# Transformer block: attention and recurrent mixing, merge, then gated feed-forward

A Trainium2 kernel in Tile, and a series of changes to it. Each change is traced through the code, then its result is given.

The kernel streams most weight chunks by DMA on the SP queue into `raw` tiles. Activation copies such a chunk into a high F32R part, DVE subtracts to get the low part, and `mm3` accumulates three PE products per block in PSUM. Many of the products take sums of matrix blocks as operands; the sums for `w_ffn_out` are formed early on DVE and kept in DRAM as `out_kept`, to be loaded again as the `t12`, `t3b` and `t4` chunks. `weights` prefetches chunks a set number ahead, and rotating slots such as the seven `whl` slots of `wp` and `out_room` limit how many are live. Tracked dependencies and slot releases order the engines, and in the attention and output sections `tc.manual_schedule` fixes the order of the named engines to the written one.

## The kernel

This version passes the check below. Parts that the changes do not touch are left out, as marked.

~~~python
from contextlib import ExitStack
import concourse.bass as bass
import concourse.tile as tile
from concourse import mybir
from concourse._compat import with_exitstack
from concourse.masks import make_identity
F32 = mybir.dt.float32
F32R = mybir.dt.float32r
AF = mybir.ActivationFunctionType
ALU = mybir.AluOpType
PSUM = bass.MemoryType.PSUM
P = 128
D = 1024
S = 512
KT = D // P
NT = S // P
HEADS = 16
HD = 64
DFF = 2816
FT = DFF // P
MAXREL = 128
EPS = 1e-6
NEG = -1e30
GELU_C = 0.7978845608028654
GELU_A = 0.044715
C_Q, C_K, C_V, C_XR, C_GR, C_GA, C_GB = (i * D for i in range(7))
V_CW, V_CB, V_BR, V_BI, V_LAM, V_BM, V_GF = 0, 32, 40, 48, 56, 64, 80
NV = 88
CW = 256
N_PLAIN = 3
PAIR_TILES = 2 * (11 - N_PLAIN) - (4 - (N_PLAIN - 1))
@with_exitstack
def block_kernel(ctx: ExitStack, tc: tile.TileContext, x, norm_mix_g, w_in, b_merge, rel_table,
# ... lines 34 to 37 left out
    def pool_of(name, bufs=1, side="left"):
        return tc.tile_pool(name=name, bufs=bufs, side=side, reuse_waits="tile")
    def opened(name, bufs=1, side="left"):
        st = ExitStack()
        return st, st.enter_context(pool_of(name, bufs, side))
    top = ctx.enter_context(pool_of("top", 1, "right"))
    top.tile([P, 120], F32, name="top_fill")
    cp = ctx.enter_context(pool_of("cp"))
    cp.tile([P, 8], F32, name="cp_fill")
# ... lines 47 to 54 left out
    ps = ctx.enter_context(tc.tile_pool(name="ps", bufs=2, space=PSUM))
    dr = ctx.enter_context(tc.tile_pool(name="dr", bufs=1, space=bass.MemoryType.DRAM))
    def f(ap):
        return ap.bitcast(F32)
    def mm_tile(name, tag="mm"):
        return ps.tile([P, S], F32, tag=tag, bufs=4 if tag == "mm" else 2, name=name)
    def mm3(o, sh, sl, mh, ml, start, stop, parts=False):
        pe.matmul(o, sh, mh, start=start, stop=False, skip_group_check=parts)
        pe.matmul(o, sh, ml, start=False, stop=False, skip_group_check=parts)
        pe.matmul(o, sl, mh, start=False, stop=stop, skip_group_check=parts)
    def split(hi, lo, src):
        act.activation(hi, src, AF.Copy)
        dve.tensor_sub(lo, src, f(hi))
    def split_pair(o, src):
        split(o[:, 0], o[:, 1], src)
    def cols(src, col, width=CW):
        return (src, col, width)
    chunks = []
    index = {}
    def plan(name, *parts, rows=0, kts=KT):
        index[name] = len(chunks)
        chunks.append((name, parts, rows, kts))
# ... lines 77 to 82 left out
    def plan_qk(pr):
        plan(f"qk{pr}", cols(w_in, C_Q + pr * P, P), cols(w_in, C_K + pr * P, P))
# ... lines 85 to 107 left out
    def plan_out(cc, i):
        plan(f"fo{cc}_{i}", cols(w_ffn_out, cc * S, S), rows=2 * i * P, kts=2)
    def plan_block(kind, i):
        plan(f"{kind}_{i}", rows=2 * i * P)
# ... lines 112 to 115 left out
    for i in paired:
        plan_block("t12", i)
    for kind in ("t3b", "t4"):
        for i in paired:
            plan_block(kind, i)
    for i in plain[-2:]:
        plan_out(1, i)
    made = []
    whole, every = slice(0, CW), slice(0, S)
    raws = {}
    extra = {}
    def load(name, k):
        _, parts, rows, kts = chunks[index[name]]
        wide = sum(width for *_, width in parts)
        n = min(4 * CW // wide, kts - k)
        at = rows + k * P
        raw = wp.tile([P, n, wide], F32, tag="raw", bufs=3, name=f"raw_{name}_{k}")
        to = 0
        for src, col, width in parts:
            sp.dma_start(out=raw[:, :, to:to + width],
                         in_=src[at:at + n * P, col:col + width].rearrange("(k p) e -> p k e", p=P))
            to += width
        raws[name, k] = raw
    barrier = ["o_w11"]
    spare = [None]
    out_count = [0]
    out_room = [None]
    def out_home(name):
        n = out_count[0] = out_count[0] + 1
        pl, bufs = (wp, 4) if n % 7 in (1, 2, 3, 4) else (out_room[0], 3)
        return pl.tile([P, 2, 2, S], F32R, tag="whl", bufs=bufs, name=f"whl_{name}")
    lows = []
    def high_first(hi, lo, src):
        act.activation(hi, src, AF.Copy)
        lows.append(lambda: dve.tensor_sub(lo, src, f(hi)))
    def low_parts(n=0):
        while len(lows) > n:
            lows.pop(0)()
    out_kept = {i: dr.tile([2, P, D], F32, name=f"out_t{i}") for i in paired}
    out_raw, t4_raw = {}, {}
    to_keep = list(paired)
    def out_blocks(pl=None, tags=("raw", "raw"), bufs=3):
        i = to_keep.pop(0)
        out_raw[i] = [(pl or wp).tile([P, 2, S], F32R, tag=tag, bufs=bufs, name=f"raw_out{i}_{n}")[:] for n, tag in enumerate(tags)]
        out_raw[i] = [f(raw) for raw in out_raw[i]]
        for n, raw in enumerate(out_raw[i]):
            at = (2 * i + n) * P
            sp.dma_start(out=raw, in_=w_ffn_out[at:at + P, :].rearrange("p (c n) -> p c n", c=2))
    def out_sums_kept():
        i = next(iter(out_raw))
        one, two = out_raw.pop(i)
        tc.keep_in_program_order(dve.tensor_sub(one[:, 1], one[:, 1], one[:, 0]))
        dve.tensor_sub(two[:, 1], two[:, 1], one[:, 1])
        dve.tensor_sub(one[:, 0], two[:, 1], one[:, 0])
        dve.tensor_sub(two[:, 0], two[:, 0], two[:, 1])
        for n, raw in enumerate((one, two)):
            sp.dma_start(out=out_kept[i][n], in_=raw.rearrange("p c n -> p (c n)"))
    def out_sums(name, rows):
        kind, i = name.split("_")
        i = int(i)
        if kind == "t4":
            hl = spare[0].tile([P, 2, S], F32R, tag="act", bufs=13, name=f"whl_{name}")
        else:
            hl = out_home(name)
        if kind == "t4":
            if i not in t4_raw:
                raw = wp.tile([P, 2, S], F32, tag="raw", bufs=3, name=f"raw_{name}")
                for n, i_ in enumerate(paired[i - paired[0]:][:2]):
                    sp.dma_start(out=raw[:, n], in_=out_kept[i_][1, :, 0:S])
                    t4_raw[i_] = raw[:, n]
            raw = t4_raw[i]
        else:
            raw = wp.tile([P, 2, S], F32, tag="raw", bufs=3, name=f"raw_{name}")
        if kind == "t12":
            sp.dma_start(out=raw[:], in_=out_kept[i][:, :, S:].rearrange("c p n -> p c n"))
        elif kind == "t3b":
            sp.dma_start(out=raw[:, 0], in_=out_kept[i][0, :, 0:S])
            sp.dma_start(out=raw[:, 1], in_=w_ffn_out[rows + P:rows + 2 * P, S:])
        else:
            low_parts()
            high_first(hl[:, 0], hl[:, 1], raw)
            return lambda part, k, at=every: hl[:, part, at]
        low_parts()
        high_first(hl[:, 0], hl[:, 1], raw[:])
        return lambda part, k, at=every: hl[:, part, k, at]
    v_t1, v_t2 = [], []
    def v_raw(kind, kh, half, u):
        raw = wp.tile([P, 2, S], F32, tag="raw", bufs=3, name=f"raw_v_{kind}_{kh}{half}{u}")
# ... lines 204 to 208 left out
    def v_weight_sums(u):
        b11, b12, b22 = v_raw("t", 0, 0, u), v_raw("t", 0, 1, u), v_raw("t", 1, 1, u)
        t1, t2 = (aw.tile([P, 2, S], F32, tag="v", bufs=4, name=f"v_t{n}_{u}")[:] for n in (1, 2))
# ... lines 212 to 215 left out
    def v_weights(kind):
        hl = [wp.tile([P, 2, 2, S], F32R, tag="whl", bufs=4, name=f"whl_v_{kind}_{u}") for u in range(2)]
# ... lines 218 to 231 left out
    kept_sums = {(w, n): dr.tile([2, P, D], F32, name=f"{w}_t{n}") for w, n in (("o", 1), ("o", 2), ("f", 1), ("f", 2), ("f", 3))}
    kept_parts = {(w, n): dr.tile([2, P, 2 * D], F32, name=f"{w}_hl{n}") for w, n in (("o", 3), ("o", 4), ("f", 4))}
    def kept_block(dst, w, kh, half, u):
        at = kh * S + u * CW
        sp.dma_start(out=dst, in_={"o": w_o, "f": w_ffn_in}[w][at:at + CW, half * S:half * S + S].rearrange("(k p) e -> p k e", p=P))
    def sums_kept(pl, w, u):
        tiles = [pl.tile([P, 2, S], F32R, tag=f"b{n}", name=f"{w}_b{n}_{u}")[:] for n in range(4)]
        b11, b12, b21, b22 = (f(b) for b in tiles)
        for n, b in enumerate((b11, b12, b21, b22)):
            kept_block(b, w, n // 2, n % 2, u)
        tc.keep_in_program_order(dve.tensor_sub(b12, b12, b11))
        dve.tensor_sub(b22, b22, b12)
        dve.tensor_sub(b11, b22, b11)
        dve.tensor_sub(b21, b21, b22)
        for n, b in ((1, b12), (2, b22), (3, b11)):
            if (w, n) in kept_sums:
                sp.dma_start(out=kept_sums[w, n][u], in_=b.rearrange("p k e -> p (k e)"))
        for n, hi, lo in ((3, tiles[1], tiles[0]), (4, tiles[3], tiles[2])):
            if (w, n) not in kept_parts:
                continue
            act.activation(hi, f(lo), AF.Copy)
            dve.tensor_sub(lo, f(lo), f(hi))
            for part, o in enumerate((hi, lo)):
                sp.dma_start(out=kept_parts[w, n][u][:, part * D:(part + 1) * D], in_=f(o).rearrange("p k e -> p (k e)"))
    o_room = []
    def kept_weights(w, kind):
        if (w, kind) == ("f", "t4"):
            hl = [[sums_room.tile([P, 2, S], F32R, tag=f"t{1 + u}{part}", bufs=1, name=f"whl_f_t4_{u}{part}") for part in range(2)]
# ... lines 260 to 267 left out
        hl = [pl.tile([P, 2, 2, S], F32R, tag="whl", bufs=bufs, name=f"whl_{w}_{kind}_{u}") for u in range(2)]
        for u in range(2):
# ... lines 270 to 272 left out
            raw = wp.tile([P, 2, S], F32, tag="raw", bufs=3, name=f"raw_{w}_{kind}_{u}")
# ... lines 274 to 280 left out
    def f_side(unit):
        return S if unit[2] != "2" else (DFF - 4 * S) // 2
    def f_raw(unit, kind, kh, side, u):
# ... lines 284 to 286 left out
        raw = pl.tile([P, 2, S], F32, tag="raw", bufs=bufs, name=f"raw_{unit}_{kind}_{kh}{side}{u}")
# ... lines 288 to 290 left out
    def f_sum(unit, n, u, a, b):
        t = f_sums[n, u] = sums_room.tile([P, 2, S], F32, tag=f"t{n}{u}", bufs=1, name=f"t{n}_{unit}_{u}")[:, :, 0:f_side(unit)]
        return dve.tensor_sub(t, a, b)
    def f_weights(unit, kind):
        hl = [wp.tile([P, 2, 2, S], F32R, tag="whl", bufs=4, name=f"whl_{unit}_{kind}_{u}")[:, :, :, 0:f_side(unit)]
# ... lines 296 to 319 left out
    def prefetch(n):
        while len(made) < min(n, len(chunks), index.get(barrier[0], len(chunks))):
# ... lines 322 to 337 left out
            for k in range(0, kts, step):
                n_ = min(step, kts - k)
                if name in extra:
                    hl = extra[name].tile([P, 2, n_, wide], F32R, tag="whl", bufs=4, name=f"whl_{name}_{k}")
                elif name[:2] == "fo":
                    hl = out_home(name)
                else:
                    hl = wp.tile([P, 2, n_, wide], F32R, tag="whl", bufs=4, name=f"whl_{name}_{k}")
# ... lines 346 to 351 left out
            made.append(lambda part, k, at, tiles=tiles, step=step: tiles[k // step][:, part, k % step, at])
    def weights(name, ahead=1):
        prefetch(index[name] + 1 + ahead)
        if index[name] + 1 == len(made):
            low_parts()
        return made[index[name]]
    def project(o, whl, c, xs, lo=0, hi=S):
        n = len(xs)
        for k in range(n):
# ... lines 361 to 363 left out
    xt = [nm.tile([P, D], F32, name=f"x{t}") for t in range(NT)]
    for t in range(2):
        sp.dma_start(out=xt[t][:], in_=x[t * P:(t + 1) * P, :])
    idle = tg_.tile([P, S], mybir.dt.bfloat16, tag="tg", name="idle")
    dve.memset(idle[:], 0.0)
    busy = ps.tile([P, S], F32, tag="mm", bufs=4, name="busy")
    for _ in range(16):
        pe.matmul(busy[:], idle[:, 0:P], idle[:], start=True, stop=True)
    gm_r = nm.tile([8, P], F32, name="gm_r")
    act.dma_start(out=gm_r[:], in_=norm_mix_g.rearrange("(t p) -> t p", p=P))
    ident = cp.tile([P, P], F32, name="ident")
    make_identity(nc, ident[:])
    eps_t = cp.tile([P, 1], F32, name="eps_t")
    dve.memset(eps_t[:], EPS)
    warm = cp.tile([P, 1], F32, name="warm")
# ... lines 379 to 384 left out
    wrg_raw = nm.tile([P, 8, 2, 64], F32, name="wrg_raw")
# ... lines 386 to 389 left out
    vr = nm.tile([NV, P], F32, name="vr")
# ... lines 391 to 397 left out
    tab = nm.tile([HEADS, 2 * MAXREL + 1], F32, name="tab")
    act.dma_start(out=tab[:], in_=rel_table)
    def rstd(ssq, name):
        sd = cp.tile([P, 1], F32, tag="sd", bufs=4, name=f"sd_{name}")
        act.activation(sd[:], ssq, AF.Sqrt, bias=eps_t[:], scale=1.0 / D)
        rs = cp.tile([P, 1], F32, tag="rs", bufs=4, name=f"rs_{name}")
        dve.reciprocal(rs[:], sd[:])
        return rs
    def norm_half(pl, src, ssq, g, dst, half, name, whole_of, then=None, between=None, order=(0, 2, 4, 6), banks=None):
        xs = []
        for i in range(2):
            t = 2 * half + i
            rs = rstd(ssq[t], f"{name}{t}")
            xsc = pl.tile([P, D], F32, tag="xs", bufs=2, name=f"xs_{name}{t}")
# ... lines 412 to 415 left out
        for jp in order:
            if between:
                between(jp)
            pts = (banks(jp) if banks else
                   [ps.tile([P, 256], F32, tag=tag, bufs=2, name=f"pt_{name}{half}_{jp + j}") for j, tag in enumerate("ts")])
# ... lines 421 to 433 left out
    def features(pl, tag, name):
        t = pl.tile([P, KT, 2, S], F32R, tag=tag, name=name)
        return t, [t[:, k] for k in range(KT)]
    gm_p = ps.tile([P, S], F32, tag="s", bufs=2, name="gm_p")
    pe.transpose(gm_p[:, 0:8], gm_r[:], ident[0:8, 0:8])
    gm = cp.tile([P, 8], F32, name="gm")
    xn_all, xnT = features(xnp, "xn", "xnT")
    vc = cp.tile([P, NV], F32, name="vc")
    hb = cp.tile([P, 32], F32, name="hb")
    gf = vc[:, V_GF:V_GF + 8]
    def vectors():
        vp = ps.tile([P, S], F32, tag="t", bufs=2, name="vp")
# ... lines 446 to 449 left out
    def softplus_neg():
        lam = vc[:, V_LAM:V_LAM + 8]
        al = cp.tile([P, 8], F32, name="sp_al")
        act.activation(al[:], lam, AF.Abs)
        e = cp.tile([P, 8], F32, name="sp_e")
        act.activation(e[:], al[:], AF.Exp, scale=-1.0)
        e2 = cp.tile([P, 8], F32, name="sp_e2")
        dve.tensor_scalar(e2[:], e[:], 2.0, None, ALU.add)
        r = cp.tile([P, 8], F32, name="sp_r")
        dve.reciprocal(r[:], e2[:])
        s = cp.tile([P, 8], F32, name="sp_s")
        pool.tensor_mul(s[:], e[:], r[:])
        s2 = cp.tile([P, 8], F32, name="sp_s2")
        pool.tensor_mul(s2[:], s[:], s[:])
        poly = cp.tile([P, 8], F32, name="sp_p")
# ... lines 465 to 471 left out
        neg = cp.tile([P, 8], F32, name="sp_n")
# ... lines 473 to 475 left out
        sp2 = cp.tile([P, 8], F32, name="sp2")
        pool.tensor_scalar(sp2[:], neg[:], 2.0, None, ALU.mult)
        sp4 = cp.tile([P, 8], F32, name="spm4")
# ... lines 479 to 481 left out
    def junk_of(pl, tag, bufs, name):
        return pl.tile([P, D], F32, tag=tag, bufs=bufs, name=f"junk_{name}")
    def rstds(half):
        q = cp.tile([P, 4], F32, tag="ssq", bufs=4, name=f"ssq{half}")
        sd = cp.tile([P, 2], F32, tag="sd", bufs=4, name=f"sd_mix{half}")
        rs = cp.tile([P, 2], F32, tag="rs", bufs=4, name=f"rs_mix{half}")
# ... lines 488 to 498 left out
        return sd, rs
    def scaled_rows(half, i, xs, rs, at, eng=None):
        dst, src = xs[i][:, at], xt[2 * half + i][:, at]
        if eng is act:
# ... lines 503 to 505 left out
    def scaled_first(half):
        xs = [nm.tile([P, D], F32, tag="xs", bufs=2, name=f"xs_mix{2 * half + i}") for i in range(2)]
# ... lines 508 to 515 left out
    def turned(half, xs, jp):
        pts = [ps.tile([P, 256], F32, tag=tag, bufs=2, name=f"pt_mix{half}_{jp}{tag}") for tag in "ts"]
# ... lines 518 to 525 left out
    def part_of(k, part, half):
        return xnT[k][:, part, half * 256:half * 256 + 256]
    def chunk_in_parts(name):
        tiles = [wp.tile([P, 2, 4, CW], F32R, tag="whl", bufs=4, name=f"whl_{name}_{k}") for k in (0, 4)]
# ... lines 530 to 551 left out
    wrg = rw2.tile([P, 2, 8, P], F32R, bufs=1, name="wrg")
# ... lines 553 to 587 left out
    ext = nm.tile([HEADS, 640], F32, tag="junk", bufs=1, name="ext")
    ext_d = dr.tile([HEADS, 640], F32, name="ext_d")
# ... lines 590 to 592 left out
    def bias_tile(h):
        b = aw.tile([P, S], F32, tag="bias", bufs=2, name=f"bias{h}")
# ... lines 595 to 603 left out
    def conv_in(j, po_xr):
        xc = rw.tile([P, S], F32, tag="xc", name=f"xc{j}")
# ... lines 606 to 612 left out
    def conv_out(j, xc):
        xch = rw2.tile([P, 2, S], F32R, tag="xch", name=f"xch{j}")
# ... lines 615 to 621 left out
    def gelu_in(j, po_gr):
        g = rw.tile([P, S], F32, tag="g", name=f"g{j}")
# ... lines 624 to 633 left out
    def rnn_gate_products(j, xch, tag):
        pos = [ps.tile([P, S], F32, tag=tag, bufs=4 if tag == "mm" else 2, name=f"rg{j}_{n}") for n in range(2)]
# ... lines 636 to 641 left out
    def rnn_gates(j, xc, pos, g):
        gates = []
        for n in range(2):
            gt = rw.tile([P, S], F32, tag=f"gt{n}", bufs=(2, 3)[n], name=f"gt{j}_{n}")
# ... lines 646 to 651 left out
        if j % 2 == 0:
            u_pairs.append(rw.tile([P, 2, S], F32, tag="u", bufs=2, name=f"u{j}"))
# ... lines 654 to 657 left out
        a = rw.tile([P, S], F32, tag="a", bufs=3, name=f"a{j}")
# ... lines 659 to 662 left out
    def rnn_scan(j, u, a, ti, g):
# ... lines 664 to 666 left out
        if j % 2 == 0:
            rnn_pairs.append(rnp.tile([P, 2, 2, S], F32R, tag="big", bufs=4, name=f"rnn{j}"))
# ... lines 669 to 675 left out
    def gates_of(j):
        pos = [rnn_gate_products(j + c, conv[j + c][1], ("s", "mm")[c]) for c in range(2)]
        for c in range(2):
            xc, _, g = conv.pop(j + c)
            held.append(rnn_gates(j + c, xc, pos[c], g))
        act.activation(u_pairs[-1][:], u_pairs[-1][:], AF.Sqrt, scale=-1.0)
        while held:
            rnn.append(rnn_scan(*held.pop(0)))
# ... lines 684 to 692 left out
    def z_tiles(w, js):
        for j in js:
            late = w == "a" and j >= 4
            t = zp.tile([P, 2, S], F32, tag="late" if late else f"z{w}{j}", bufs=2 if late else 1, name=f"z{w}{j}")
            for c in range(2):
                (ta if w == "a" else zB)[j + c] = t[:, c]
# ... lines 699 to 701 left out
    def gate(w, j):
        po = tile_of(f"g{'ab'[w]}{j - j % 2}", j % 2, "t" if j < 2 and w == 0 else "mm")
        act.activation((ta, zB)[w][j], po[:], AF.Tanh, bias=hb[:, 16 + 8 * w + j:17 + 8 * w + j], scale=0.5)
# ... lines 705 to 721 left out
    for j in range(0, KT, 2):
# ... lines 723 to 736 left out
        if j in (0, 2):
            for tags in (("b0", "b1"), ("b2", "b3"))[j > 0:]:
                out_blocks(obp, tags, 1)
                out_sums_kept()
        if j:
            sums_kept(obp, "oof"[j // 2 - 1], (0, 1, 0)[j // 2 - 1])
    def blocks(ap):
        return ap.rearrange("p (b i) -> p b i", i=P)
    def backwards(ap):
        return blocks(ap)[:, :, ::-1]
    def halves(e):
        own, other = slice(e * HD, e * HD + HD), slice(HD - e * HD, 2 * HD - e * HD)
        return own, other
    qk = {}
    def qk_pool(pr):
        return aw if pr % 2 else qkp
    def q_tile(pr):
        po = mm_tile(f"po_q{pr}")
        project(po, weights(f"qk{pr}"), 0, xnT)
        q = qk_pool(pr).tile([P, 2, S], F32R, tag="qk", bufs=3, name=f"q{pr}")
        for e in range(2):
            own, other = halves(e)
            src = backwards(po[own, :])
            act.activation(blocks(q[own, e]), src, AF.Copy, scale=0.125)
            dve.scalar_tensor_tensor(blocks(q[other, e]), src, 0.125, blocks(f(q[own, e])), ALU.mult, ALU.subtract)
        qk[pr] = [q]
    def k_tile(pr):
        po = mm_tile(f"po_k{pr}")
        project(po, weights(f"qk{pr}"), 1, xnT)
        kh = qk_pool(pr).tile([P, 2, S], F32R, tag="qk", bufs=3, name=f"kh{pr}")
        kl = qk_pool(pr).tile([P, 2, S], F32R, tag="qk", bufs=3, name=f"kl{pr}")
        for e in range(2):
            own, other = halves(e)
            act.activation(kh[own, e], po[own, :], AF.Copy)
            dve.tensor_sub(kl[own, e], po[own, :], f(kh[own, e]))
            act.activation(kh[other, e], po[own, :], AF.Copy)
            pool.tensor_copy(kl[other, e], kl[own, e])
        qk[pr] += [kh, kl]
    q_tile(0)
    out_blocks(obp, ("b2", "b3"), 1)
    out_sums_kept()
    k_tile(0)
    sums_kept(obp, "f", 1)
    ob_stack.close()
    rw2_stack.close()
# ... lines 782 to 785 left out
    def x_block(half, kh, part):
        return xn_all[:, 4 * kh:4 * kh + 4, part, half * 256:half * 256 + 256]
    def x_sums():
        s, s3 = (zp.tile([P, 4, 256], F32, tag="late", bufs=2, name=f"v_s{n}")[:] for n in (1, 3))
        out = {}
        def parted(key, src):
            pl, tag = (aw, "v") if key == "s4" else (aw2, "pt")
            hi, lo = (pl.tile([P, 4, 256], F32R, tag=tag, bufs=4, name=f"v_{key}{n}") for n in "hl")
            split(hi[:], lo[:], src)
            out[key] = hi, lo
        def chain(dst, first_, *rest):
            (op, one, two) = first_
            tc.keep_in_program_order(op(dst, one, two))
            for op, one in rest:
                op(dst, dst, one)
        add, sub = dve.tensor_add, dve.tensor_sub
        chain(s, (add, x_block(1, 0, 0), x_block(1, 1, 0)), (add, x_block(1, 0, 1)), (add, x_block(1, 1, 1)))
        parted("s1", s)
        chain(s, (sub, s, x_block(0, 0, 0)), (sub, x_block(0, 0, 1)))
        parted("s2", s)
        chain(s3, (sub, x_block(0, 0, 0), x_block(1, 0, 0)), (add, x_block(0, 0, 1)), (sub, x_block(1, 0, 1)))
        chain(s, (sub, x_block(0, 1, 0), s), (add, x_block(0, 1, 1)))
        return out, parted, s, s3
    def v_pairs(gr, half):
        if gr in v_groups[0]:
            o = aw.tile([P, 2, S], F32R, tag="v", bufs=4, name=f"v{gr}_{half}")[:]
        elif gr == v_groups[1][0]:
            o = v_big[0][:, half]
        else:
            o = zp.tile([P, 2, S], F32R, tag="late", bufs=2, name=f"v{gr}_{half}")[:]
# ... lines 816 to 818 left out
    def v_all(sums):
        out, parted, s, s3 = sums
        x_, y_ = ([mm_tile(f"v_{n}{a}", tag) for a in range(2)] for n, tag in (("x", "mm"), ("y", "t")))
        z_ = [mm_tile(f"v_z{a}") for a in range(2)]
        def product(banks, kind, rows, start):
            w = weights(f"v_{kind}")
            for a in range(2):
# ... lines 826 to 846 left out
        keeps = [rnp.tile([P, 2, 2, S], F32, tag="big", bufs=4, name=f"v_keep{n}") for n in range(2)]
        v_big.append(rnp.tile([P, 2, 2, S], F32R, tag="big", bufs=4, name="v_big"))
# ... lines 849 to 866 left out
    def scores(h):
        pr, e = divmod(h, 2)
        q, kh, kl = qk[pr]
        bias = bias_tile(h)
        lsum = cp.tile([P, NT], F32, tag="lsum", bufs=2, name=f"l{h}")
        nmax = cp.tile([P, NT], F32, tag="nmax", bufs=2, name=f"m{h}")
        rl = cp.tile([P, NT], F32, tag="rl", bufs=2, name=f"rl{h}")
        prob = [aw2.tile([P, (qb + 1) * P], F32, tag=f"p{qb}", name=f"p{h}_{qb}") for qb in range(NT)]
        low = ps.tile([P, S], F32, tag="s", bufs=2, name=f"s{h}_01")
        scs = [low[:, 0:P], low[:, 256:512], mm_tile(f"s{h}_2"), ps.tile([P, S], F32, tag="s", bufs=2, name=f"s{h}_3")]
        def products(qb):
            w = (qb + 1) * P
            sc = scs[qb][:, 0:w]
            qs = q[:, e, qb * P:(qb + 1) * P]
            pe.matmul(sc, qs, kh[:, e, 0:w], start=True, stop=False, skip_group_check=qb < 2)
            pe.matmul(sc, qs, kl[:, e, 0:w], start=False, stop=True, skip_group_check=qb < 2)
        products(0)
        for qb in range(NT):
            w = (qb + 1) * P
            if qb < NT - 1:
                products(qb + 1)
            dve.tensor_tensor_reduce(prob[qb][:], scs[qb][:, 0:w], bias[:, S - w:S], -1.0, 3e38, ALU.add, ALU.min, nmax[:, qb:qb + 1])
            act.activation(prob[qb][:], prob[qb][:], AF.Exp, bias=nmax[:, qb:qb + 1], scale=-1.0, accum_out=lsum[:, qb:qb + 1])
        dve.reciprocal(rl[:], lsum[:])
        for qb in range(NT):
            eng = dve if qb == NT - 1 and h % 4 == 1 and h > 1 else pool
            eng.tensor_scalar(prob[qb][:], prob[qb][:], rl[:, qb:qb + 1], 1.0, ALU.mult, ALU.mult)
        return prob
    def transposed(h, prob):
        pp = [aw2.tile([P, 2, S], F32R, tag="pt", bufs=4, name=f"pp{h}_{i}") for i in range(3)]
        for i, kbs in enumerate(((0,), (1,), (2, 3))):
            pt = mm_tile(f"pT{h}_{i}") if i == 2 else ps.tile([P, S], F32, tag="t", bufs=2, name=f"pT{h}_{i}")
# ... lines 899 to 908 left out
    def weigh(h, pp):
        pr, e = divmod(h, 2)
        own, other = halves(e)
        if e == 0:
            oacc.append(tg_.tile([P, S], F32, tag="tg", name=f"oacc{pr}"))
        acc = oacc[pr]
        po = mm_tile(f"o{h}")
        for kb in range(NT):
            i, lo, n = ((0, 0, 512), (1, 0, 384), (2, 0, 256), (2, 256, 128))[kb]
            st = vs[pr // 2][kb][:, pr % 2, 2 * e:2 * e + 2].rearrange("p a d -> p (a d)")
            for part in range(2):
                pe.matmul(po[:, S - n:S], st, pp[i][:, part, lo:lo + n], start=kb == 0 and part == 0, stop=kb == NT - 1 and part == 1)
        act.activation(acc[own, :], po[other, :], AF.Copy)
        dve.tensor_add(acc[own, :], po[own, :], acc[own, :])
        if e == 1:
            if pr % 2 == 0:
                aT_pairs.append(rnp.tile([P, 2, 2, S], F32R, tag="big", bufs=4, name=f"aT{pr}"))
            o = aT_pairs[-1][:, pr % 2]
            split(blocks(o[:, 0]), blocks(o[:, 1]), backwards(acc[:]))
            aT.append(o)
# ... lines 929 to 934 left out
    def kept_at(n, where):
        if n in where and out_raw:
            out_sums_kept()
        if n + 1 in where and to_keep:
            out_blocks()
    q_tile(1)
    k_tile(1)
    sums = x_sums()
    probs = {}
    for j in range(KT):
        if j in (4, 6):
            probs[j // 2 - 2] = scores(j // 2 - 2)
        po = mm_tile(f"po_yb{j}")
        project(po, weights(f"yb{j - j % 2}"), j % 2, rnn)
        if j in (3, 5):
            v_weight_sums(j // 2 - 1)
        dve.scalar_tensor_tensor(zB[j], zB[j], 1.0, po[:], ALU.add, ALU.mult)
    with tc.manual_schedule(engines={mybir.EngineType.PE}):
        v_all(sums)
        for h in range(HEADS):
            pp = transposed(h, probs.pop(h))
            fill(h)
            if h + 2 < HEADS:
                probs[h + 2] = scores(h + 2)
            weigh(h, pp)
            kept_at(h, (1, 9, 11, 13))
# ... lines 961 to 967 left out
    o_room.append(owp)
    low_, high_ = slice(0, 256), slice(256, S)
    for j in range(KT):
        py = mm_tile(f"po_ya{j}")
        project(py, weights(f"ya{j - j % 2}", 2 if j >= 4 else 1), j % 2, aT)
        dve.scalar_tensor_tensor(ta[j], ta[j], 1.0, py[:], ALU.add, ALU.mult)
        dve.tensor_add(ta[j], ta[j], zB[j])
        at = low_ if j < 4 else every
        split(mT[j][:, 0, at], mT[j][:, 1, at], ta[j][:, at])
        if j < 4:
            s3 = tg_.tile([P, 256], F32, tag="tg", name=f"ms3_{j}")
# ... lines 979 to 987 left out
        kept_at(j, ())
# ... lines 989 to 991 left out
    hp = ctx.enter_context(pool_of("h", 1, "right"))
    sums_room = ctx.enter_context(pool_of("sums", 1, "right"))
    hn_stack, hnp = opened("hnT", 1, "right")
    ht = [hp.tile([P, D], F32, name=f"h{t}") for t in range(NT)]
# ... lines 996 to 998 left out
    bl = {(kh, half): hnp.tile([P, 2, 4, 256], F32R, name=f"hn{kh}{half}") for kh, half in ((0, 0), (1, 0), (1, 1))}
    x32 = [x32p.tile([P, 2, S], F32, name=f"x32_{i}") for i in range(4)]
    def f_at(k, half):
        return x32[k // 2][:, k % 2, half * 256:half * 256 + 256]
    def hn_at(k, part, half):
        return bl[k // 4, half][:, part, k % 4] if (k // 4, half) in bl else None
# ... lines 1005 to 1007 left out
    q2 = [cp.tile([P, 2], F32, name=f"hsq2_{t}") for t in range(NT)]
    def o_product(banks, kind, rows, start):
        w = weights(f"o_{kind}", 2)
        src, kh, half = m_rows[rows]
# ... lines 1012 to 1016 left out
    def o_add(banks, half, cc, last=False):
        for a in range(2):
# ... lines 1019 to 1023 left out
            if last:
                junk = tg_.tile([P, S], F32, tag="tg", name=f"hj{t}_{cc}")
                act.activation(junk[:], hs, AF.Square, accum_out=q2[t][:, cc:cc + 1])
    def o_rows(half):
        for a in range(2):
            t = 2 * half + a
            q = cp.tile([P, 1], F32, tag="ssq", bufs=4, name=f"hsq{t}")
# ... lines 1031 to 1063 left out
    def act_tile(i):
        if i not in act2:
            act2[i] = acp.tile([P, 2, S], F32, tag="act", name=f"act{i}")
        return act2[i]
    bt = {n: btp.tile([P, 2, 4, 256], F32R, name=f"bt{n}") for n in ("s1", "s2", "s3", "s4")}
    f_rows = {"w11": (0, 0), "w21": (1, 0), "t4": (1, 1), "t1": "s1", "t2": "s2", "w22": "s4", "t3": "s3"}
    def f_product(banks, unit, kind, start, ahead=1, of=(0, 1), ks=range(4)):
        w = weights(f"{unit}_{kind}", ahead)
        rows = f_rows[kind]
        src = bt[rows] if isinstance(rows, str) else bl[rows]
        for a in of:
            at = slice(a * P, (a + 1) * P)
            for k in ks:
                mm3(banks[a], src[:, 0, k, at], src[:, 1, k, at], w(0, k), w(1, k), start and k == 0, k == 3, parts=True)
    def f_banks(unit, name, tag="mm"):
        return [mm_tile(f"{unit}_{name}{a}", tag)[:, 0:f_side(unit)] for a in range(2)]
    def f_keep(pl, unit, name, **kw):
        t = pl.tile([P, 2, S], F32, name=f"keep_{unit}_{name}", **kw)
        return [t[:, a, 0:f_side(unit)] for a in range(2)]
    def kept(o, banks):
        for a in range(2):
            act.activation(o[a], banks[a], AF.Copy)
    def gated(unit, half, side, banks, keep=None):
        for a in range(2):
            o = sg[2 * half + a, side]
            if unit[1] == "g":
                if keep:
                    dve.tensor_add(o, banks[a], keep[a])
                ins = act.activation(o, o if keep else banks[a], AF.Silu)
                if unit == f_units[0] and half == side == a == 0:
                    tc.keep_in_program_order(ins)
            else:
                if keep:
                    dve.tensor_add(keep[a], banks[a], keep[a])
                (pool if keep and (unit != f_units[-1] or side) else dve).tensor_mul(o, o, keep[a] if keep else banks[a])
    def turns_of(n, sg):
        def turn(side, i):
            j = 8 * n + side * (f_side(f"fg{n}") // P) + i
            pt = mm_tile(f"pt_act{j}", "t" if n == 2 and i == 2 else "s")
            for t in range(NT):
                pe.transpose(pt[:, t * P:(t + 1) * P], sg[t, side][:, i * P:(i + 1) * P], ident[:])
            act.activation(act_tile(j // 2)[:, j % 2], pt[:], AF.Copy)
        return [lambda side=side, i=i: turn(side, i) for side in (1, 0) for i in range(f_side(f"fg{n}") // P)]
    turns = []
    def turn(n=2):
        for _ in range(min(n, len(turns))):
            turns.pop(0)()
    sg = {}
    for t in range(NT):
        o = acp.tile([P, 2, S], F32, tag="act", name=f"sg0_{t}")
# ... lines 1114 to 1121 left out
    def turned_in(jp):
        return fz if jp in (6, 2) else [mm_tile(f"pt_ffn1_{jp + j}", "s") for j in range(2)]
# ... lines 1124 to 1128 left out
    def of_x(kh, half, i):
        return x32[2 * kh + i][:, :, half * 256:half * 256 + 256]
    ss = {n: acp.tile([P, 4, 256], F32, tag="act", name=f"sum_{n}") for n in ("s1", "s2", "s3", "s4")}
    def own_half(n, i):
        return ss[n][:, 2 * i:2 * i + 2]
# ... lines 1134 to 1159 left out
    def split_act(i):
        o = act2[i]
        if i == 0:
            hi = acp.tile([P, 2, S], F32R, tag="act", bufs=13, name=f"act_hi{i}")
        else:
            hi = sums_room.tile([P, 2, S], F32R, tag=("t10", "t11", "t20", "t21")[i - 1], bufs=1, name=f"act_hi{i}")
        lo = acp.tile([P, 2, S], F32R, tag="act", bufs=13, name=f"act_lo{i}")
        act.activation(hi[:], o[:], AF.Copy)
        (dve if i > 2 else pool).tensor_sub(lo[:], o[:], f(hi[:]))
        for c in range(2):
            actT[2 * i + c] = (hi[:, c], lo[:, c])
    for unit in f_units[1:]:
        n, last = int(unit[2]), unit == f_units[-1]
        if unit[1] == "g":
            sg = {(t, side): sc.tile([P, S], F32, tag="sg", bufs=8, name=f"sg{n}_{t}{side}")[:, 0:f_side(unit)]
# ... lines 1175 to 1183 left out
        x1, x2, z1 = (f_keep(sc, unit, n_, tag="keep", bufs=3) for n_ in ("x1", "x2", "z1"))
        f_product(fx, unit, "w11", True)
        kept(x1, fx)
        turn()
        f_product(fz, unit, "t1", True)
        kept(z1, fz)
        turn()
        f_product(fx, unit, "t2", False)
        kept(x2, fx)
        turn()
        if last:
            split_act(0)
        f_product(fz, unit, "w22", False)
        gated(unit, 0, 1, fz, x2)
        turn()
# ... lines 1199 to 1202 left out
        fy = f_banks(unit, "y", "t")
        f_product(fy, unit, "w21", True)
        gated(unit, 0, 0, fy, x1)
        f_product(fx, unit, "t4", False, 2 if last else 1)
        gated(unit, 1, 0, fx)
        if unit[1] == "u":
# ... lines 1209 to 1211 left out
    osq = [cp.tile([P, 4], F32, name=f"osq{t}") for t in range(NT)]
# ... lines 1213 to 1215 left out
    def pair_tile(i, name):
        if spare_tags:
            return sums_room.tile([P, 2, 2, 256], F32R, tag=spare_tags.pop(), bufs=1, name=f"{name}{i}")
        return ohp[0].tile([P, 2, 2, 256], F32R, tag="act", bufs=PAIR_TILES, name=f"{name}{i}")
    def a_first(i):
        o, left[i] = act2[i], pair_tile(i, "left")
        split(left[i][:, :, 0], left[i][:, :, 1], o[:, :, 0:256])
    def a_sums(i):
        o, right_[i] = act2[i], pair_tile(i, "right")
        s = tg_.tile([P, 2, 256], F32, tag="tg", name=f"s_{i}")
        a11, a12, a21, a22 = (o[:, c, t * 256:t * 256 + 256] for t in range(2) for c in range(2))
        dve.tensor_add(s[:, 1], a21, a22)
        dve.tensor_sub(s[:, 0], s[:, 1], a11)
        dve.tensor_sub(a11, a11, a21)
        dve.tensor_sub(a12, a12, s[:, 0])
        split(right_[i][:, :, 0], right_[i][:, :, 1], s[:])
    def a_second(i):
        split(left[i][:, :, 0], left[i][:, :, 1], act2[i][:, :, 0:256])
    def a_last(i):
        split(right_[i][:, 0, 0], right_[i][:, 0, 1], act2[i][:, 1, 256:])
    def out_pair(o, t, i, w, start=False, at=every):
        for c in range(2):
            toks = slice(t * P, (t + 1) * P)
            mm3(o, actT[2 * i + c][0][:, toks], actT[2 * i + c][1][:, toks], w(0, c, at), w(1, c, at),
                start and c == 0, False, parts=True)
    def out_block(o, lhs, which, a, w, k, start, at=every):
        toks = slice(a * P, (a + 1) * P)
        mm3(o, lhs[:, which, 0, toks], lhs[:, which, 1, toks], w(0, k, at), w(1, k, at), start, False, parts=True)
    def h_add(cc, t, po, at=every):
        hs = ht[t][:, cc * S + at.start:cc * S + at.stop]
        dve.tensor_add(hs, po, hs)
    def h_sum(cc, t, po, i, at=every):
        hs = ht[t][:, cc * S + at.start:cc * S + at.stop]
        dve.tensor_add(hs, po, hs)
        junk = tg_.tile([P, S], F32, tag="tg", name=f"oj{t}_{i}")
        act.activation(junk[:, at], hs, AF.Square, accum_out=osq[t][:, i:i + 1])
    scaled = {}
    def h_scale(cc, t, at=every):
        if t not in scaled:
            scaled[t] = ohp[0].tile([P, D], F32, tag="act", bufs=PAIR_TILES, name=f"hg{t}")
        n = slice(cc * S + at.start, cc * S + at.stop)
        dve.tensor_mul(scaled[t][:, n], ht[t][:, n], g_fin[:, n])
    parts = {}
    def out_norm(t, i):
        part = cp.tile([P, 1], F32, tag="part", bufs=5, name=f"part{t}_{i}")
        dve.tensor_scalar(part[:], osq[t][:, i:i + 1], 1.0 / D, parts[t][:, 0:1] if i else EPS, ALU.mult, ALU.add)
        parts[t] = part
    def h_norm(t, i):
        o = scaled[t]
        sd = cp.tile([P, 1], F32, tag="sd", bufs=4, name=f"osd{t}")
        act.activation(sd[:], osq[t][:, i:i + 1], AF.Sqrt, bias=parts[t][:], scale=1.0 / D)
        rs = cp.tile([P, 1], F32, tag="rs", bufs=4, name=f"ors{t}")
        dve.reciprocal(rs[:], sd[:])
        act.activation(o[:, 0:384], o[:, 0:384], AF.Copy, scale=rs[:, 0:1])
        dve.tensor_scalar(o[:, 384:], o[:, 384:], rs[:, 0:1], None, ALU.mult)
        sp.dma_start(out=out[t * P:(t + 1) * P, 384:], in_=o[:, 384:])
        act.dma_start(out=out[t * P:(t + 1) * P, 0:384], in_=o[:, 0:384])
    def bank(tag, name):
        return ps.tile([P, S], F32, tag=tag, bufs=4 if tag == "mm" else 2, name=name)
    def spread(todo, n):
        for _ in range(min(n, len(todo))):
            todo.pop(0)()
    with tc.manual_schedule(engines={mybir.EngineType.PE, mybir.EngineType.DVE}):
        po = [bank("mm", f"po_out0_{t}") for t in range(NT)]
        firsts = [lambda i=i: a_first(i) for i in paired]
        sums = [lambda i=i: a_sums(i) for i in paired]
        for i in plain:
            w = weights(f"fo0_{i}", 3)
            for t in range(NT):
                out_pair(po[t][:], t, i, w, i == 0)
            if i + 2 in plain:
                split_act(i + 2)
            if i == 0:
# ... lines 1289 to 1292 left out
                ohp.append(ctx.enter_context(pool_of("act_hi", 1, "right")))
                out_room[0] = ctx.enter_context(pool_of("out", 1, "right"))
                barrier[0] = None
            else:
                for _ in range(2):
                    spread(firsts, 1)
                    spread(sums, 1)
                spread(firsts, 1)
        pq = [bank("s", f"p_out{a}") for a in range(2)]
        last_pairs = paired[-3:]
        def two_sided(one, two, then=None):
            held_ = []
            for n, i in enumerate(paired):
                one(n, i)
                if i in last_pairs:
                    held_.append(lambda n=n, i=i: two(n, i))
                else:
                    two(n, i)
                if then:
                    then(n)
            for what in held_:
                what()
        pw = {}
        def p_one(n, i):
            pw[i] = weights(f"fo0_{i}", 4 if n < 4 else 2)
            if n == 0:
                for t in (2, 3):
                    h_add(0, t, po[t][:])
            for a in range(2):
                out_block(pq[a][:], left[i], 0, a, pw[i], 0, n == 0)
            if i == paired[-1]:
                for a in range(2):
                    h_add(0, a, pq[a][:])
        def p_two(n, i):
            for a in range(2):
                out_block(po[a][:], left[i], 1, a, pw[i], 1, False)
        def p_then(n):
            spread(firsts, 1)
            if n in (1, 3):
                spread(sums, 1)
        two_sided(p_one, p_two, p_then)
        for a in range(2):
            h_sum(0, a, po[a][:], 0)
        po = [bank("mm", f"po_out1_{t}") for t in range(NT)]
        ws = [weights(f"fo1_{i}", 2) for i in plain[:-2]]
        for ts in ((2, 3), (0, 1)):
            for i, w in zip(plain[:-2], ws):
                for t in ts:
                    out_pair(po[t][:], t, i, w, i == 0)
        todo = [lambda i=i: a_second(i) for i in paired]
        qq = [bank("t", f"q_out{a}") for a in range(2)]
        def t_one(n, i):
            spread(sums, 1)
            pw[i] = weights(f"t12_{i}", 4)
            for a in range(2):
                out_block(pq[a][:], right_[i], 0, a, pw[i], 1, False)
            if i == paired[-1]:
                for a in range(2):
                    h_add(1, a, pq[a][:])
        def t_two(n, i):
            for a in range(2):
                out_block(qq[a][:], right_[i], 1, a, pw[i], 0, n == 0)
        two_sided(t_one, t_two, lambda n: spread(todo, n > 0))
        for a in range(2):
            h_add(1, 2 + a, qq[a][:])
        spread(todo, len(todo))
        weights(f"t3b_{paired[-1]}", 0)
        if plain[:-2]:
            h_add(1, 3, po[3][:, CW:S], slice(CW, S))
        for i in paired:
            a_last(i)
        weights(f"t4_{paired[3]}", 0)
        g_fin = acp.tile([P, D], F32, tag="act", bufs=13, name="g_fin")
        pool.dma_start(out=g_fin[:], in_=final_norm_g.partition_broadcast(P))
        ws = [weights(f"t3b_{i}", 0) for i in paired]
        pairs_ = list(zip(ws, paired))
        for some in (pairs_[:-6], pairs_[-6:]):
            for w, i in some:
                for a in range(2):
                    out_block(pq[a][:], left[i], 0, a, w, 0, False)
            if some is not pairs_ and len(some) == 6:
                for a in range(2):
                    h_add(1, 2 + a, pq[a][:])
                weights(f"t4_{paired[-1]}", 0)
            for w, i in some:
                for a in range(2):
                    out_block(qq[a][:], left[i], 1, a, w, 1, False)
        for a in range(2):
            h_scale(0, a)
            out_norm(a, 0)
        wl = [weights(f"fo1_{i}", 0) for i in plain[-2:]]
        for a in range(2):
            for i in paired:
                out_block(pq[a][:], right_[i], 0, a, weights(f"t4_{i}", 0), 0, False)
            h_add(1, a, qq[a][:])
            if a:
                h_sum(0, 2, pq[0][:], 0)
        h_scale(0, 2)
        pieces = [*((t, every) for t in range(3)), (3, slice(0, CW)), (3, slice(CW, S))]
        last = bank("t", "po_last")
        for n, (t, at) in enumerate(pieces):
            o = po[t][:, at] if n < 4 else last[:, 0:CW]
            for i, w in zip(plain[-2:], wl):
                out_pair(o, t, i, w, (n == 4 or not plain[:-2]) and i == plain[-2], at)
            if n == 0:
                h_sum(0, 3, pq[1][:], 0)
# ... lines 1399 to 1408 left out
_INS = ["x", "norm_mix_g", "w_in", "b_merge", "rel_table", "w_attn_out", "conv_w", "conv_b", "w_rg_r", "b_rg_r",
        "w_rg_i", "b_rg_i", "rg_lambda", "w_rnn_out", "w_o", "norm_ffn_g", "w_ffn_in", "w_ffn_out", "final_norm_g"]
def kernel(**inputs):
# ... lines 1412 to 1416 left out
    for name in _INS:
# ... lines 1418 to 1421 left out
        args.append(nc.dram_tensor(f"in_{name}_dram", a.shape, mybir.dt.from_np(a.dtype), kind="ExternalInput").ap())
    args.append(nc.dram_tensor("out_0_dram", (S, D), F32, kind="ExternalOutput").ap())
# ... lines 1424 to 1428 left out
~~~

## The check

Each version is built for the chip and then run in the instruction-level simulator with its race detector on. The run must end, and the outputs must be finite and agree with the reference within bounds. A version can fail by a data race (a PSUM bank conflict among them), a semaphore race, a deadlock, NaN or inf, wrong values, a read of memory that it has not written, or a refusal by the build. The simulator fills memory that was never written with NaN and refuses most reads of bytes that still belong to an earlier tile. Tile gives a tile its slot at its first write; tiles of one tag take their slots in the order in which the code first writes them, while other ready work may be reordered; a deadlock over slots is found when the kernel is built.

## Change 1, to the kernel above

~~~diff
--- before.py
+++ after.py
@@ -152,24 +152,32 @@
         while len(lows) > n:
             lows.pop(0)()
     out_kept = {i: dr.tile([2, P, D], F32, name=f"out_t{i}") for i in paired}
-    out_raw, t4_raw = {}, {}
+    out_raw, t4_raw = [], {}
     to_keep = list(paired)
-    def out_blocks(pl=None, tags=("raw", "raw"), bufs=3):
-        i = to_keep.pop(0)
-        out_raw[i] = [(pl or wp).tile([P, 2, S], F32R, tag=tag, bufs=bufs, name=f"raw_out{i}_{n}")[:] for n, tag in enumerate(tags)]
-        out_raw[i] = [f(raw) for raw in out_raw[i]]
-        for n, raw in enumerate(out_raw[i]):
-            at = (2 * i + n) * P
-            sp.dma_start(out=raw, in_=w_ffn_out[at:at + P, :].rearrange("p (c n) -> p c n", c=2))
+    def out_blocks(tiles, i, at=every):
+        for n, raw in enumerate(tiles):
+            rows = (2 * i + n) * P
+            sp.dma_start(out=raw, in_=w_ffn_out[rows:rows + P, :].rearrange("p (c n) -> p c n", c=2)[:, :, at])
+        out_raw.append((tiles, i, at))
     def out_sums_kept():
-        i = next(iter(out_raw))
-        one, two = out_raw.pop(i)
+        (one, two), i, at = out_raw.pop(0)
         tc.keep_in_program_order(dve.tensor_sub(one[:, 1], one[:, 1], one[:, 0]))
         dve.tensor_sub(two[:, 1], two[:, 1], one[:, 1])
         dve.tensor_sub(one[:, 0], two[:, 1], one[:, 0])
         dve.tensor_sub(two[:, 0], two[:, 0], two[:, 1])
         for n, raw in enumerate((one, two)):
-            sp.dma_start(out=out_kept[i][n], in_=raw.rearrange("p c n -> p (c n)"))
+            sp.dma_start(out=out_kept[i][n].rearrange("p (c n) -> p c n", c=2)[:, :, at], in_=raw)
+    halves_left = []
+    def out_half():
+        if out_raw:
+            out_sums_kept()
+        elif halves_left or to_keep:
+            if not halves_left:
+                i = to_keep.pop(0)
+                halves_left.extend((i, slice(lo, lo + CW)) for lo in (0, CW))
+            i, at = halves_left.pop(0)
+            tiles = [tg_.tile([P, 2, CW], F32, tag="tg", name=f"half_out{i}_{at.start}_{n}")[:] for n in range(2)]
+            out_blocks(tiles, i, at)
     def out_sums(name, rows):
         kind, i = name.split("_")
         i = int(i)
@@ -736,7 +744,7 @@
                 gates_of(j)
         if j in (0, 2):
             for tags in (("b0", "b1"), ("b2", "b3"))[j > 0:]:
-                out_blocks(obp, tags, 1)
+                out_blocks([f(obp.tile([P, 2, S], F32R, tag=tag, name=f"{tag}_out{j}")[:]) for tag in tags], to_keep.pop(0))
                 out_sums_kept()
         if j:
             sums_kept(obp, "oof"[j // 2 - 1], (0, 1, 0)[j // 2 - 1])
@@ -773,8 +781,6 @@
             pool.tensor_copy(kl[other, e], kl[own, e])
         qk[pr] += [kh, kl]
     q_tile(0)
-    out_blocks(obp, ("b2", "b3"), 1)
-    out_sums_kept()
     k_tile(0)
     sums_kept(obp, "f", 1)
     ob_stack.close()
@@ -932,11 +938,6 @@
                 z_tiles("a", (h - 8,))
             return gate(0, h - 8)
         (k_tile if h % 2 else q_tile)(2 + h // 2)
-    def kept_at(n, where):
-        if n in where and out_raw:
-            out_sums_kept()
-        if n + 1 in where and to_keep:
-            out_blocks()
     q_tile(1)
     k_tile(1)
     sums = x_sums()
@@ -957,7 +958,10 @@
             if h + 2 < HEADS:
                 probs[h + 2] = scores(h + 2)
             weigh(h, pp)
-            kept_at(h, (1, 9, 11, 13))
+            if h in (1,):
+                out_sums_kept()
+            if h + 1 in (1,):
+                out_blocks([wp.tile([P, 2, S], F32, tag="raw", bufs=3, name=f"raw_out{h}_{n}")[:] for n in range(2)], to_keep.pop(0))
     aw2_stack.close()
     aw_stack.close()
     ms_stack, msp = opened("ms")
@@ -985,7 +989,6 @@
             dve.tensor_sub(ta[j][:, low_], ta[j][:, low_], ta[i][:, low_])
             split_pair(msT[j], ta[j])
             split(msT[i][:, 0, low_], msT[i][:, 1, low_], ta[i][:, low_])
-        kept_at(j, ())
     z_stack.close()
     qk_stack.close()
     rnn_stack.close()
@@ -1168,6 +1171,9 @@
         (dve if i > 2 else pool).tensor_sub(lo[:], o[:], f(hi[:]))
         for c in range(2):
             actT[2 * i + c] = (hi[:, c], lo[:, c])
+    def spare_work(kind):
+        if unit in f_units[1:5] and kind in ("w11", "t1", "w21", "t4"):
+            out_half()
     for unit in f_units[1:]:
         n, last = int(unit[2]), unit == f_units[-1]
         if unit[1] == "g":
@@ -1184,17 +1190,21 @@
         x1, x2, z1 = (f_keep(sc, unit, n_, tag="keep", bufs=3) for n_ in ("x1", "x2", "z1"))
         f_product(fx, unit, "w11", True)
         kept(x1, fx)
+        spare_work("w11")
         turn()
         f_product(fz, unit, "t1", True)
         kept(z1, fz)
+        spare_work("t1")
         turn()
         f_product(fx, unit, "t2", False)
         kept(x2, fx)
+        spare_work("t2")
         turn()
         if last:
             split_act(0)
         f_product(fz, unit, "w22", False)
         gated(unit, 0, 1, fz, x2)
+        spare_work("w22")
         turn()
         if last:
             split_act(1)
@@ -1203,8 +1213,10 @@
         fy = f_banks(unit, "y", "t")
         f_product(fy, unit, "w21", True)
         gated(unit, 0, 0, fy, x1)
+        spare_work("w21")
         f_product(fx, unit, "t4", False, 2 if last else 1)
         gated(unit, 1, 0, fx)
+        spare_work("t4")
         if unit[1] == "u":
             turns += turns_of(n, sg)
     turn(3)
@@ -1275,7 +1287,7 @@
     def spread(todo, n):
         for _ in range(min(n, len(todo))):
             todo.pop(0)()
-    with tc.manual_schedule(engines={mybir.EngineType.PE, mybir.EngineType.DVE}):
+    with tc.manual_schedule(engines={mybir.EngineType.PE, mybir.EngineType.DVE, mybir.EngineType.Activation}):
         po = [bank("mm", f"po_out0_{t}") for t in range(NT)]
         firsts = [lambda i=i: a_first(i) for i in paired]
         sums = [lambda i=i: a_sums(i) for i in paired]
~~~

The `w_ffn_out` sums partly move from `kept_at` into `out_half`, run on half-width `tg` tiles among the `f_units` products, and the final manual schedule now also fixes Activation's order. Two things are to be checked: whether both halves of `out_kept[i]` are written for every `i` in `paired`, and whether Activation's written order there never waits on work queued behind it.

`PAIR_TILES` counts `11 - N_PLAIN` = 8 pairs in `paired`. The loop over `j` handles two at `j == 0` and one at `j == 2`, and heads 0 and 1 load and sum a fourth, so four stay in `to_keep`. `out_half` loads a half in one call and sums and stores it in the next: 4 × 2 × 2 = 16 calls. The four units of `f_units[1:5]` each make four, at "w11", "t1", "w21" and "t4". Slices 0 to 255 and 256 to 511 of both `c` cover each pair, so all of `out_kept` is written.

Activation fills `whl` tiles in 4 + 3 slots, reused seven chunks apart. With a lookahead of at most 4 the old readers are written earlier, and the products still held back for `last_pairs` are not among them. Only `weights(f"t3b_{paired[-1]}", 0)` reaches forward: the eighth `t3b` copy needs the first one's slot, whose products are written later. Those wait only for earlier-written copies, low parts, `a_second` and `h_add`, so PE runs them, frees the slot, and Activation continues.

Verdict: it passes the check.

Result: the version passed the check.

## Change 2, on top of change 1

This one passes the check and is taken as given; some later changes start from it.

~~~diff
--- before.py
+++ after.py
@@ -129,7 +129,7 @@
         wide = sum(width for *_, width in parts)
         n = min(4 * CW // wide, kts - k)
         at = rows + k * P
-        raw = wp.tile([P, n, wide], F32, tag="raw", bufs=3, name=f"raw_{name}_{k}")
+        raw = out_raw_home(name) if name[:2] == "fo" else wp.tile([P, n, wide], F32, tag="raw", bufs=3, name=f"raw_{name}_{k}")
         to = 0
         for src, col, width in parts:
             sp.dma_start(out=raw[:, :, to:to + width],
@@ -140,6 +140,11 @@
     spare = [None]
     out_count = [0]
     out_room = [None]
+    raw_count = [0]
+    def out_raw_home(name):
+        n = raw_count[0] = raw_count[0] + (out_room[0] is not None)
+        pl, bufs = (out_room[0], 2) if n % 5 in (2, 4) else (wp, 3)
+        return pl.tile([P, 2, S], F32, tag="raw", bufs=bufs, name=f"raw_{name}")
     def out_home(name):
         n = out_count[0] = out_count[0] + 1
         pl, bufs = (wp, 4) if n % 7 in (1, 2, 3, 4) else (out_room[0], 3)
@@ -187,13 +192,13 @@
             hl = out_home(name)
         if kind == "t4":
             if i not in t4_raw:
-                raw = wp.tile([P, 2, S], F32, tag="raw", bufs=3, name=f"raw_{name}")
+                raw = out_raw_home(name)
                 for n, i_ in enumerate(paired[i - paired[0]:][:2]):
                     sp.dma_start(out=raw[:, n], in_=out_kept[i_][1, :, 0:S])
                     t4_raw[i_] = raw[:, n]
             raw = t4_raw[i]
         else:
-            raw = wp.tile([P, 2, S], F32, tag="raw", bufs=3, name=f"raw_{name}")
+            raw = out_raw_home(name)
         if kind == "t12":
             sp.dma_start(out=raw[:], in_=out_kept[i][:, :, S:].rearrange("c p n -> p c n"))
         elif kind == "t3b":
@@ -1172,7 +1177,7 @@
         for c in range(2):
             actT[2 * i + c] = (hi[:, c], lo[:, c])
     def spare_work(kind):
-        if unit in f_units[1:5] and kind in ("w11", "t1", "w21", "t4"):
+        if unit in f_units[1:5] and kind in ("w11", "t1", "w22", "t4"):
             out_half()
     for unit in f_units[1:]:
         n, last = int(unit[2]), unit == f_units[-1]
@@ -1292,7 +1297,7 @@
         firsts = [lambda i=i: a_first(i) for i in paired]
         sums = [lambda i=i: a_sums(i) for i in paired]
         for i in plain:
-            w = weights(f"fo0_{i}", 3)
+            w = weights(f"fo0_{i}", 3 + (i == plain[-1]))
             for t in range(NT):
                 out_pair(po[t][:], t, i, w, i == 0)
             if i + 2 in plain:
@@ -1306,9 +1311,8 @@
                 out_room[0] = ctx.enter_context(pool_of("out", 1, "right"))
                 barrier[0] = None
             else:
-                for _ in range(2):
-                    spread(firsts, 1)
-                    spread(sums, 1)
+                spread(firsts, 1)
+                spread(sums, 1)
                 spread(firsts, 1)
         pq = [bank("s", f"p_out{a}") for a in range(2)]
         last_pairs = paired[-3:]
@@ -1340,7 +1344,7 @@
                 out_block(po[a][:], left[i], 1, a, pw[i], 1, False)
         def p_then(n):
             spread(firsts, 1)
-            if n in (1, 3):
+            if n in (1, 3, 5):
                 spread(sums, 1)
         two_sided(p_one, p_two, p_then)
         for a in range(2):
@@ -1355,16 +1359,17 @@
         qq = [bank("t", f"q_out{a}") for a in range(2)]
         def t_one(n, i):
             spread(sums, 1)
-            pw[i] = weights(f"t12_{i}", 4)
+            pw[i] = weights(f"t12_{i}", min(4, len(paired) - 1 - n))
             for a in range(2):
                 out_block(pq[a][:], right_[i], 0, a, pw[i], 1, False)
             if i == paired[-1]:
                 for a in range(2):
                     h_add(1, a, pq[a][:])
+                weights(f"t3b_{paired[1]}", 0)
         def t_two(n, i):
             for a in range(2):
                 out_block(qq[a][:], right_[i], 1, a, pw[i], 0, n == 0)
-        two_sided(t_one, t_two, lambda n: spread(todo, n > 0))
+        two_sided(t_one, t_two, lambda n: spread(todo, n > 3))
         for a in range(2):
             h_add(1, 2 + a, qq[a][:])
         spread(todo, len(todo))
@@ -1400,6 +1405,7 @@
             if a:
                 h_sum(0, 2, pq[0][:], 0)
         h_scale(0, 2)
+    with tc.manual_schedule(engines={mybir.EngineType.PE, mybir.EngineType.DVE}):
         pieces = [*((t, every) for t in range(3)), (3, slice(0, CW)), (3, slice(CW, S))]
         last = bank("t", "po_last")
         for n, (t, at) in enumerate(pieces):
~~~

## Change 3, on top of change 1

~~~diff
--- before.py
+++ after.py
@@ -1172,7 +1172,7 @@
         for c in range(2):
             actT[2 * i + c] = (hi[:, c], lo[:, c])
     def spare_work(kind):
-        if unit in f_units[1:5] and kind in ("w11", "t1", "w21", "t4"):
+        if unit in f_units[1:5] and kind in ("w11", "t1", "w22", "t4"):
             out_half()
     for unit in f_units[1:]:
         n, last = int(unit[2]), unit == f_units[-1]
@@ -1194,7 +1194,6 @@
         turn()
         f_product(fz, unit, "t1", True)
         kept(z1, fz)
-        spare_work("t1")
         turn()
         f_product(fx, unit, "t2", False)
         kept(x2, fx)
~~~

The kinds on which `spare_work` calls `out_half` become "w11", "t1", "w22" and "t4", and the `spare_work("t1")` call is deleted. Two things are to be checked: whether each `tg` tile of a half is free when its load is placed, and whether the remaining `out_half` calls write both halves of `out_kept[i]` for every `i` in `paired`.

`out_half` makes its two `tg` tiles only when `out_raw` is empty, so one half is live at a time. Its DVE subtractions and two stores are written in the following `out_half` call, and the next load comes in the call after that. A load's slots are therefore freed by stores written before it, also where a half is loaded at "t4" and summed at the next unit's "w11". This place holds.

`paired` has 8 pairs, 3 to 10. Three are summed in `obp` and one at heads 0 and 1, which leaves 7 to 10: eight halves at two calls each, or 16 calls. The list names four kinds, but no `spare_work("t1")` remains, and the "t2" and "w21" calls match nothing. Only "w11", "w22" and "t4" act: 3 × 4 units = 12 calls.

Twelve calls finish six halves, those of 7, 8 and 9. Pair 10 is still in `to_keep` after the loop. Chunk `t12_10` then loads `out_kept[i][:, :, S:]` with `i` = 10, a DRAM tile that nothing has written, so the load reads the NaN that fills it.

Verdict: it produces NaN or inf.

Result: the version produced NaN or inf.

~~~text
NonfiniteError: out_t10_99 has 131072 nan elements, 100%
~~~

## Change 4, on top of change 2

~~~diff
--- before.py
+++ after.py
@@ -1297,7 +1297,7 @@
         firsts = [lambda i=i: a_first(i) for i in paired]
         sums = [lambda i=i: a_sums(i) for i in paired]
         for i in plain:
-            w = weights(f"fo0_{i}", 3 + (i == plain[-1]))
+            w = weights(f"fo0_{i}", 3)
             for t in range(NT):
                 out_pair(po[t][:], t, i, w, i == 0)
             if i + 2 in plain:
@@ -1311,8 +1311,9 @@
                 out_room[0] = ctx.enter_context(pool_of("out", 1, "right"))
                 barrier[0] = None
             else:
-                spread(firsts, 1)
-                spread(sums, 1)
+                for _ in range(2):
+                    spread(firsts, 1)
+                    spread(sums, 1)
                 spread(firsts, 1)
         pq = [bank("s", f"p_out{a}") for a in range(2)]
         last_pairs = paired[-3:]
@@ -1344,7 +1345,7 @@
                 out_block(po[a][:], left[i], 1, a, pw[i], 1, False)
         def p_then(n):
             spread(firsts, 1)
-            if n in (1, 3, 5):
+            if n in (1, 3):
                 spread(sums, 1)
         two_sided(p_one, p_two, p_then)
         for a in range(2):
@@ -1359,17 +1360,16 @@
         qq = [bank("t", f"q_out{a}") for a in range(2)]
         def t_one(n, i):
             spread(sums, 1)
-            pw[i] = weights(f"t12_{i}", min(4, len(paired) - 1 - n))
+            pw[i] = weights(f"t12_{i}", 4)
             for a in range(2):
                 out_block(pq[a][:], right_[i], 0, a, pw[i], 1, False)
             if i == paired[-1]:
                 for a in range(2):
                     h_add(1, a, pq[a][:])
-                weights(f"t3b_{paired[1]}", 0)
         def t_two(n, i):
             for a in range(2):
                 out_block(qq[a][:], right_[i], 1, a, pw[i], 0, n == 0)
-        two_sided(t_one, t_two, lambda n: spread(todo, n > 3))
+        two_sided(t_one, t_two, lambda n: spread(todo, n > 0))
         for a in range(2):
             h_add(1, 2 + a, qq[a][:])
         spread(todo, len(todo))
~~~

The lookaheads and the `spread` timing return to their earlier values, while `out_raw_home`, the "w22" point and the separate schedule for the last pieces stay. Two things are to be checked: whether the lookahead of 4 in `t_one` takes only `whl` and `raw` slots that earlier-written work frees, and whether each `left` and `right_` tile is written before its `out_block` reads it.

`out_home` spreads `whl` over 4 slots of `wp` and 3 of `out_room` in a cycle of seven. At position `n` of the `t12` loop the newest chunk is four ahead, so its slot belongs to the chunk three back. For `n` of 3 to 7 that is the `t12` chunk at position 0 to 4, while `last_pairs` holds back only 5 to 7, so both its products are written. For `n` below 3 the slots come from `fo0` chunks and `fo1_0`, whose products end before the loop. `out_raw_home` has 3 + 2 slots, reused five calls apart. A chunk's low part is emitted by `low_parts()` before the next chunk's `high_first`, so its `raw` readers are written by then.

The plain loop runs three `firsts` and two `sums` at `i` = 1 and again at 2: six `left` and four `right_` tiles. `p_then` adds `left` 7 and 8 after `n` = 0 and 1, ahead of `n` = 6 and 7, and `right_` 5 and 6 at `n` = 1 and 3. `t_one` writes the last two at `n` = 0 and 1. Every tile precedes its `out_block`. `a_second`, now issued from `n` = 1 on, follows all eight `a_sums` and every `fo0` product that reads `left`.

Verdict: it passes the check.

Result: the version passed the check.

## Change 5, on top of change 2

~~~diff
--- before.py
+++ after.py
@@ -1311,8 +1311,9 @@
                 out_room[0] = ctx.enter_context(pool_of("out", 1, "right"))
                 barrier[0] = None
             else:
-                spread(firsts, 1)
-                spread(sums, 1)
+                for _ in range(2):
+                    spread(firsts, 1)
+                    spread(sums, 1)
                 spread(firsts, 1)
         pq = [bank("s", f"p_out{a}") for a in range(2)]
         last_pairs = paired[-3:]
@@ -1344,7 +1345,7 @@
                 out_block(po[a][:], left[i], 1, a, pw[i], 1, False)
         def p_then(n):
             spread(firsts, 1)
-            if n in (1, 3, 5):
+            if n in (1, 3):
                 spread(sums, 1)
         two_sided(p_one, p_two, p_then)
         for a in range(2):
@@ -1359,7 +1360,7 @@
         qq = [bank("t", f"q_out{a}") for a in range(2)]
         def t_one(n, i):
             spread(sums, 1)
-            pw[i] = weights(f"t12_{i}", min(4, len(paired) - 1 - n))
+            pw[i] = weights(f"t12_{i}", 4)
             for a in range(2):
                 out_block(pq[a][:], right_[i], 0, a, pw[i], 1, False)
             if i == paired[-1]:
~~~

The doubled `firsts` and `sums` spreads and the constant lookahead of 4 in `t_one` return, while the early `t3b` request and the later `a_second` spreads stay. Two things are to be checked: whether the chunks fetched ahead near the end of the `t12` blocks need only `whl` slots whose readers come earlier, and whether `a_second` overwrites `left[i]` only after its `fo0` products.

`weights(f"t12_{i}", 4)` fetches four chunks past the current one, so positions 4 to 7 of the eight `t12` blocks bring in `t3b_3` to `t3b_6`. The seven `whl` slots are reused seven chunks apart, so these take the slots of `t12_4` to `t12_7`, positions 1 to 4. `two_sided` holds back only positions 5 to 7, so both products of the old chunks are written at least three blocks earlier. The call `weights(f"t3b_{paired[1]}", 0)` finds `t3b_4` already made and adds nothing. On Activation these copies thus wait only for work written earlier.

`left[i]` is read for `fo0` by `p_one` and `p_two`, all inside the first `two_sided`, whose held products are written before it returns. `a_second` starts in the second `two_sided`, where `spread(todo, n > 3)` issues one at each `n` of 4 to 7 and `spread(todo, len(todo))` the other four. Its writes follow those reads. It also needs `a_sums(i)` first: four come in the plain loop, two in `p_then` and two at `n` = 0 and 1 of `t_one`, eight in all. The `t3b` products come after every `a_second`.

Verdict: it passes the check.

Result: the version passed the check.

## Change 6, on top of change 1

~~~diff
--- before.py
+++ after.py
@@ -1172,7 +1172,7 @@
         for c in range(2):
             actT[2 * i + c] = (hi[:, c], lo[:, c])
     def spare_work(kind):
-        if unit in f_units[1:5] and kind in ("w11", "t1", "w21", "t4"):
+        if unit in f_units[1:5] and kind in ("t1", "t2", "w21", "t4"):
             out_half()
     for unit in f_units[1:]:
         n, last = int(unit[2]), unit == f_units[-1]
~~~

The kinds on which `spare_work` calls `out_half` change from "w11", "t1", "w21" and "t4" to "t1", "t2", "w21" and "t4". Two things are to be checked: whether the `out_half` calls over `f_units[1:5]` still write both halves of every remaining `out_kept[i]`, and whether the `tg` tiles of a half are released before a later tile needs their slots.

Before the feed-forward units, three pairs are summed in `obp` and one at heads 0 and 1, so of the 8 pairs in `paired` four are left in `to_keep`. Each has two halves, and each half takes one `out_half` call to load and one to sum and store: 16 calls. All four kinds, "t1", "t2", "w21" and "t4", have a `spare_work` call in the unit loop, and `f_units[1:5]` holds four units, which gives 16. Every unit finishes both halves of one pair, and the last store is written before the output chunks read `out_kept`.

A half's two `tg` tiles are [P, 2, CW] in F32, 2 KiB per partition, as large as a [P, S] tile of that tag. `out_half` loads only while `out_raw` is empty, so two are live at most, the number the version it starts from also uses. Loads at "t1" and "w21" are closed at "t2" and "t4", whose two stores are the last reads. The next load, and later the `s_` tiles of `a_sums`, are written after those stores, so a slot taken over from a half is freed by work written earlier.

Verdict: it passes the check.

Result: the version passed the check.

## Change 7, on top of change 6

~~~diff
--- before.py
+++ after.py
@@ -1172,7 +1172,7 @@
         for c in range(2):
             actT[2 * i + c] = (hi[:, c], lo[:, c])
     def spare_work(kind):
-        if unit in f_units[1:5] and kind in ("t1", "t2", "w21", "t4"):
+        if unit in f_units[1:5] and kind in ("w11", "t2", "w22", "w21"):
             out_half()
     for unit in f_units[1:]:
         n, last = int(unit[2]), unit == f_units[-1]
@@ -1198,13 +1198,11 @@
         turn()
         f_product(fx, unit, "t2", False)
         kept(x2, fx)
-        spare_work("t2")
         turn()
         if last:
             split_act(0)
         f_product(fz, unit, "w22", False)
         gated(unit, 0, 1, fz, x2)
-        spare_work("w22")
         turn()
         if last:
             split_act(1)
~~~

The kinds on which `spare_work` calls `out_half` become "w11", "t2", "w22" and "w21", and the `spare_work("t2")` and `spare_work("w22")` calls are deleted. Two things are to be checked: whether the calls left empty `to_keep`, `halves_left` and `out_raw` before `out_kept` is read, and whether each half's `tg` tiles stay intact from load to store.

`to_keep` holds four pairs when the unit loop starts: `paired` is 3 to 10, three pairs are summed in `obp`, and one at heads 0 and 1. Pairs 7 to 10 are two halves each, and a half needs two `out_half` calls, so 16 are required. The kinds are now "w11", "t2", "w22" and "w21", but the calls that remain are "w11", "t1", "w21" and "t4". Only "w11" and "w21" match, twice in each of the four units of `f_units[1:5]`: 8 calls.

A half is loaded at "w11" and summed at "w21" of the same unit. No second half is loaded between them, because `out_half` sums first while `out_raw` has an entry, and the tracked reads of the stores keep the slots. So the `tg` tiles stay intact.

Eight calls store four halves, those of 7 and 8. `halves_left` and `out_raw` are empty, but 9 and 10 are still in `to_keep`. The `t12` chunks follow `paired`, so `t12_9` is the first to read unwritten DRAM, in `out_kept[9]`, and what it reads is NaN.

Verdict: it produces NaN or inf.

Result: the version produced NaN or inf.

~~~text
NonfiniteError: out_t9_98 has 131072 nan elements, 100%
~~~
